# Earlier prefetch of the recurrent-gate weights at the head-to-LRU boundary, with a reordered LRU buffer overlay and relocated waits

A Trainium2 kernel in raw Bass, reviewed for correctness before it was run.

## The reference

~~~python
import jax, jax.numpy as jnp
from jax import lax
import numpy as np
D_MODEL = 1024
BATCH = 1
SEQ = 512
DEPTH = 2
DEC_BATCH = 8
DEC_SEQ = 4
PAST_LEN = 4096
PAGE_SIZE = 128
D_FF = 2816
ML_HEADS = 4
ML_DK = 128
ML_DV = D_MODEL // ML_HEADS
GLA_HEADS = 4
GLA_DK = 128
GLA_DV = D_MODEL // GLA_HEADS
GLA_RANK = 16
GLA_TAU = 16.0
LRU_WIDTH = D_MODEL
LRU_BLOCKS = 8
LRU_BW = LRU_WIDTH // LRU_BLOCKS
LRU_C = 8.0
CONV_W = 4
CHUNK = 64
N_BRANCH = 3
EPS = 1e-6
ML_QK = ML_HEADS * ML_DK
GLA_QK = GLA_HEADS * GLA_DK
SPLITS = (ML_QK, ML_QK, D_MODEL, D_MODEL, 2 * ML_HEADS, GLA_QK, GLA_QK, D_MODEL, D_MODEL, GLA_RANK, LRU_WIDTH, LRU_WIDTH, N_BRANCH * D_MODEL)
D_IN = ML_QK * 2 + D_MODEL * 2 + 2 * ML_HEADS + GLA_QK * 2 + D_MODEL * 2 + GLA_RANK + LRU_WIDTH * 2 + N_BRANCH * D_MODEL
kernel_name = 'hybrid_mlstm_gla_rglru_macaron_step'
F32 = jnp.float32
def _rmsnorm(x, g):
    xf = x.astype(F32)
    y = xf * lax.rsqrt(jnp.mean(xf * xf, axis=-1, keepdims=True) + EPS)
    return (y * g.astype(F32)).astype(x.dtype)
def _swiglu(xn, w_in, w_out):
    gu = xn @ w_in
    g, u = gu[..., :D_FF], gu[..., D_FF:]
    return (jax.nn.silu(g) * u) @ w_out
def _split_cols(a):
    return jnp.split(a, np.cumsum(SPLITS)[:-1].tolist(), axis=-1)
def _heads(a, n):
    B, T, _ = a.shape
    return a.reshape(B, T, n, -1).transpose(0, 2, 1, 3)
def _chunk_len(T):
    return CHUNK if T % CHUNK == 0 else T
def _head_layernorm(h, g):
    B, H, T, d = h.shape
    h = h.transpose(0, 2, 1, 3)
    mu = jnp.mean(h, axis=-1, keepdims=True)
    hc = h - mu
    h = hc * lax.rsqrt(jnp.mean(hc * hc, axis=-1, keepdims=True) + EPS)
    return h.reshape(B, T, H * d) * g.astype(F32)
def _head_rmsnorm(h, g):
    B, H, T, d = h.shape
    h = h.transpose(0, 2, 1, 3)
    h = h * lax.rsqrt(jnp.mean(h * h, axis=-1, keepdims=True) + EPS)
    return h.reshape(B, T, H * d) * g.astype(F32)
def _mlstm(q, k, v, log_i, log_f, C0, n0, m0):
    B, H, T, _ = q.shape
    L = _chunk_len(T)
    nc = T // L
    causal = jnp.tril(jnp.ones((L, L), dtype=bool))
    def to_chunks(a):
        return jnp.moveaxis(a.reshape(B, H, nc, L, *a.shape[3:]), 2, 0)
    def step(carry, inp):
        C, n, m = carry
        qc, kc, vc, ic, fc = inp
        b = jnp.cumsum(fc, axis=-1)
        D = jnp.where(causal, b[..., :, None] - b[..., None, :] + ic[..., None, :], -jnp.inf)
        m_inter = b + m[..., None]
        m_t = jnp.maximum(m_inter, jnp.max(D, axis=-1))
        s_inter = jnp.exp(m_inter - m_t)
        w = jnp.einsum('bhtd,bhsd->bhts', qc, kc) * jnp.exp(D - m_t[..., None])
        num = jnp.einsum('bhts,bhsv->bhtv', w, vc) + s_inter[..., None] * jnp.einsum('bhvd,bhtd->bhtv', C, qc)
        den = jnp.sum(w, axis=-1) + s_inter * jnp.einsum('bhd,bhtd->bht', n, qc)
        h = num / jnp.maximum(jnp.abs(den), jnp.exp(-m_t))[..., None]
        g = b[..., -1:] - b + ic
        m_new = jnp.maximum(b[..., -1] + m, jnp.max(g, axis=-1))
        wk = jnp.exp(g - m_new[..., None])
        decay = jnp.exp(b[..., -1] + m - m_new)
        C_new = decay[..., None, None] * C + jnp.einsum('bhsv,bhsd->bhvd', vc * wk[..., None], kc)
        n_new = decay[..., None] * n + jnp.einsum('bhs,bhsd->bhd', wk, kc)
        return (C_new, n_new, m_new), h
    carry0 = (C0.astype(F32), n0.astype(F32), m0.astype(F32))
    xs = (to_chunks(q), to_chunks(k), to_chunks(v), to_chunks(log_i), to_chunks(log_f))
    (C1, n1, m1), h = lax.scan(step, carry0, xs)
    h = jnp.moveaxis(h, 0, 2).reshape(B, H, T, -1)
    return h, C1, n1, m1
def _gla(q, k, v, log_a, S0):
    B, H, T, _ = q.shape
    L = _chunk_len(T)
    nc = T // L
    causal = jnp.tril(jnp.ones((L, L), dtype=bool))
    def to_chunks(a):
        return jnp.moveaxis(a.reshape(B, H, nc, L, *a.shape[3:]), 2, 0)
    def step(S, inp):
        qc, kc, vc, ac = inp
        b = jnp.cumsum(ac, axis=2)
        diff = jnp.where(causal[:, :, None], b[:, :, :, None, :] - b[:, :, None, :, :], -jnp.inf)
        A = jnp.einsum('bhtd,bhsd,bhtsd->bhts', qc, kc, jnp.exp(diff))
        o = jnp.einsum('bhts,bhsv->bhtv', A, vc) + jnp.einsum('bhtd,bhdv->bhtv', qc * jnp.exp(b), S)
        bL = b[:, :, -1]
        S_new = jnp.exp(bL)[..., None] * S + jnp.einsum('bhsd,bhsv->bhdv', kc * jnp.exp(bL[:, :, None] - b), vc)
        return S_new, o
    xs = (to_chunks(q), to_chunks(k), to_chunks(v), to_chunks(log_a))
    S1, o = lax.scan(step, S0.astype(F32), xs)
    o = jnp.moveaxis(o, 0, 2).reshape(B, H, T, -1)
    return o, S1
def _causal_conv(x, buf, w, b):
    T = x.shape[1]
    xp = jnp.concatenate([buf.astype(x.dtype), x], axis=1)
    y = b + sum(xp[:, j:j + T] * w[j] for j in range(CONV_W))
    return y, xp[:, -(CONV_W - 1):]
def _rglru(xc, w_a, b_a, w_i, b_i, lam, h0, pos):
    B, T, C = xc.shape
    xb = xc.reshape(B, T, LRU_BLOCKS, LRU_BW)
    r = jax.nn.sigmoid(jnp.einsum('btnc,ncd->btnd', xb, w_a.astype(F32)).reshape(B, T, C) + b_a)
    i = jax.nn.sigmoid(jnp.einsum('btnc,ncd->btnd', xb, w_i.astype(F32)).reshape(B, T, C) + b_i)
    log_a = -LRU_C * r * jax.nn.softplus(-lam.astype(F32))
    a = jnp.exp(log_a)
    mult = jnp.sqrt(-jnp.expm1(2.0 * log_a))
    mult = jnp.where((pos == 0)[None, :, None], 1.0, mult)
    u = mult * i * xc
    u = u.at[:, 0].add(a[:, 0] * h0.astype(F32))
    def comb(l, rr):
        return (l[0] * rr[0], rr[0] * l[1] + rr[1])
    _, h = lax.associative_scan(comb, (a, u), axis=1)
    return h, h[:, -1]
def _layer(x, pos, state, p):
    C0, n0, m0, S0, h0, cb0 = state
    B, T, _ = x.shape
    x = x + 0.5 * _swiglu(_rmsnorm(x, p['norm_ffn1']), p['w_ffn1_in'], p['w_ffn1_out'])
    xn = _rmsnorm(x, p['norm_mix'])
    (mq, mk, mv, mo, mg_if, gq, gk, gv, gg, glr, lx, ly, mgate) = _split_cols(xn @ p['w_in'])
    q = _heads(mq, ML_HEADS).astype(F32)
    k = _heads(mk, ML_HEADS).astype(F32) * (ML_DK ** -0.5)
    v = _heads(mv, ML_HEADS).astype(F32)
    gates = mg_if.astype(F32) + p['b_ml_if'].astype(F32)
    log_i = gates[..., :ML_HEADS].transpose(0, 2, 1)
    log_f = jax.nn.log_sigmoid(gates[..., ML_HEADS:]).transpose(0, 2, 1)
    h_ml, C1, n1, m1 = _mlstm(q, k, v, log_i, log_f, C0, n0, m0)
    y_ml = _head_layernorm(h_ml, p['g_ml_norm']) * jax.nn.sigmoid(mo.astype(F32))
    gq_ = _heads(gq, GLA_HEADS).astype(F32) * (GLA_DK ** -0.5)
    gk_ = _heads(gk, GLA_HEADS).astype(F32)
    gv_ = _heads(gv, GLA_HEADS).astype(F32)
    log_a = jax.nn.log_sigmoid((glr @ p['w_gla_lr2']).astype(F32) + p['b_gla_gate'].astype(F32)) / GLA_TAU
    o_gla, S1 = _gla(gq_, gk_, gv_, _heads(log_a, GLA_HEADS), S0)
    y_gla = _head_rmsnorm(o_gla, p['g_gla_norm']) * jax.nn.silu(gg.astype(F32))
    xc, cb1 = _causal_conv(lx, cb0, p['w_conv'], p['b_conv'])
    h_lru, h1 = _rglru(xc.astype(F32), p['w_lru_a'], p['b_lru_a'].astype(F32), p['w_lru_i'], p['b_lru_i'].astype(F32), p['lru_lambda'], h0, pos)
    y_lru = h_lru * jax.nn.gelu(ly.astype(F32))
    gm = jax.nn.sigmoid(mgate.astype(F32)).reshape(B, T, N_BRANCH, D_MODEL)
    merged = gm[:, :, 0] * y_ml + gm[:, :, 1] * y_gla + gm[:, :, 2] * y_lru
    x = x + merged.astype(x.dtype) @ p['w_out']
    x = x + 0.5 * _swiglu(_rmsnorm(x, p['norm_ffn2']), p['w_ffn2_in'], p['w_ffn2_out'])
    return x, (C1, n1, m1, S1, h1, cb1)
def setup_inputs(seed: int = 0) -> dict:
    key = jax.random.key(seed)
    ks = iter(jax.random.split(key, 48))
    def nrm(shape, s):
        return jax.random.normal(next(ks), shape, F32) * s
    Ld = DEPTH
    d = D_MODEL
    u = jax.random.uniform(next(ks), (Ld, LRU_WIDTH), F32, minval=0.9, maxval=0.999)
    sa = u ** (1.0 / LRU_C)
    lam = jnp.log(sa) - jnp.log1p(-sa)
    b_if = jnp.concatenate([nrm((Ld, ML_HEADS), 0.1), jnp.linspace(3.0, 6.0, ML_HEADS, dtype=F32)[None] + nrm((Ld, ML_HEADS), 0.1)], axis=-1)
    return {
        'x_prompt': nrm((BATCH, SEQ, d), 1.0),
        'x_sample': nrm((DEC_BATCH, DEC_SEQ, d), 1.0),
        'state_mlstm_C': nrm((Ld, DEC_BATCH, ML_HEADS, ML_DV, ML_DK), 0.05),
        'state_mlstm_n': jnp.abs(nrm((Ld, DEC_BATCH, ML_HEADS, ML_DK), 0.5)),
        'state_mlstm_m': nrm((Ld, DEC_BATCH, ML_HEADS), 1.0),
        'state_gla_S': nrm((Ld, DEC_BATCH, GLA_HEADS, GLA_DK, GLA_DV), 0.5),
        'state_lru_h': nrm((Ld, DEC_BATCH, LRU_WIDTH), 0.5),
        'state_lru_conv': nrm((Ld, DEC_BATCH, CONV_W - 1, LRU_WIDTH), 1.0),
        'norm_ffn1': 1.0 + nrm((Ld, d), 0.02),
        'w_ffn1_in': nrm((Ld, d, 2 * D_FF), d ** -0.5),
        'w_ffn1_out': nrm((Ld, D_FF, d), D_FF ** -0.5),
        'norm_mix': 1.0 + nrm((Ld, d), 0.02),
        'w_in': nrm((Ld, d, D_IN), d ** -0.5),
        'b_ml_if': b_if,
        'g_ml_norm': 1.0 + nrm((Ld, D_MODEL), 0.02),
        'w_gla_lr2': nrm((Ld, GLA_RANK, GLA_QK), GLA_RANK ** -0.5),
        'b_gla_gate': nrm((Ld, GLA_QK), 0.1),
        'g_gla_norm': 1.0 + nrm((Ld, D_MODEL), 0.02),
        'w_conv': nrm((Ld, CONV_W, LRU_WIDTH), CONV_W ** -0.5),
        'b_conv': nrm((Ld, LRU_WIDTH), 0.02),
        'w_lru_a': nrm((Ld, LRU_BLOCKS, LRU_BW, LRU_BW), LRU_BW ** -0.5),
        'b_lru_a': nrm((Ld, LRU_WIDTH), 0.1),
        'w_lru_i': nrm((Ld, LRU_BLOCKS, LRU_BW, LRU_BW), LRU_BW ** -0.5),
        'b_lru_i': nrm((Ld, LRU_WIDTH), 0.1),
        'lru_lambda': lam,
        'w_out': nrm((Ld, d, d), d ** -0.5),
        'norm_ffn2': 1.0 + nrm((Ld, d), 0.02),
        'w_ffn2_in': nrm((Ld, d, 2 * D_FF), d ** -0.5),
        'w_ffn2_out': nrm((Ld, D_FF, d), D_FF ** -0.5),
        'norm_final': 1.0 + nrm((d,), 0.02),
    }
def reference(x_prompt, x_sample, state_mlstm_C, state_mlstm_n, state_mlstm_m, state_gla_S, state_lru_h, state_lru_conv,
              norm_ffn1, w_ffn1_in, w_ffn1_out, norm_mix, w_in, b_ml_if, g_ml_norm, w_gla_lr2, b_gla_gate, g_gla_norm,
              w_conv, b_conv, w_lru_a, b_lru_a, w_lru_i, b_lru_i, lru_lambda, w_out, norm_ffn2, w_ffn2_in, w_ffn2_out,
              norm_final):
    Bp, Tp, _ = x_prompt.shape
    Ts = x_sample.shape[1]
    pos_p = jnp.arange(Tp)
    pos_s = PAST_LEN + jnp.arange(Ts)
    zero_p = (jnp.zeros((Bp, ML_HEADS, ML_DV, ML_DK), F32), jnp.zeros((Bp, ML_HEADS, ML_DK), F32),
              jnp.zeros((Bp, ML_HEADS), F32), jnp.zeros((Bp, GLA_HEADS, GLA_DK, GLA_DV), F32),
              jnp.zeros((Bp, LRU_WIDTH), F32), jnp.zeros((Bp, CONV_W - 1, LRU_WIDTH), x_prompt.dtype))
    yp, ys = x_prompt, x_sample
    new_p, new_s = [], []
    for l in range(DEPTH):
        p = {'norm_ffn1': norm_ffn1[l], 'w_ffn1_in': w_ffn1_in[l], 'w_ffn1_out': w_ffn1_out[l],
             'norm_mix': norm_mix[l], 'w_in': w_in[l], 'b_ml_if': b_ml_if[l], 'g_ml_norm': g_ml_norm[l],
             'w_gla_lr2': w_gla_lr2[l], 'b_gla_gate': b_gla_gate[l], 'g_gla_norm': g_gla_norm[l],
             'w_conv': w_conv[l], 'b_conv': b_conv[l], 'w_lru_a': w_lru_a[l], 'b_lru_a': b_lru_a[l],
             'w_lru_i': w_lru_i[l], 'b_lru_i': b_lru_i[l], 'lru_lambda': lru_lambda[l], 'w_out': w_out[l],
             'norm_ffn2': norm_ffn2[l], 'w_ffn2_in': w_ffn2_in[l], 'w_ffn2_out': w_ffn2_out[l]}
        yp, st_p = _layer(yp, pos_p, zero_p, p)
        st_in = (state_mlstm_C[l], state_mlstm_n[l], state_mlstm_m[l], state_gla_S[l], state_lru_h[l], state_lru_conv[l])
        ys, st_s = _layer(ys, pos_s, st_in, p)
        new_p.append(st_p)
        new_s.append(st_s)
    y_prompt = _rmsnorm(yp, norm_final)
    y_sample = _rmsnorm(ys, norm_final)
    p_C = jnp.stack([s[0] for s in new_p])
    p_n = jnp.stack([s[1] for s in new_p])
    p_m = jnp.stack([s[2] for s in new_p])
    p_S = jnp.stack([s[3] for s in new_p])
    p_h = jnp.stack([s[4] for s in new_p])
    p_conv = jnp.stack([s[5] for s in new_p])
    s_C = jnp.stack([s[0] for s in new_s])
    s_n = jnp.stack([s[1] for s in new_s])
    s_m = jnp.stack([s[2] for s in new_s])
    s_S = jnp.stack([s[3] for s in new_s])
    s_h = jnp.stack([s[4] for s in new_s])
    s_conv = jnp.stack([s[5] for s in new_s])
    return (y_prompt, y_sample, p_C, p_n, p_m, p_S, p_h, p_conv, s_C, s_n, s_m, s_S, s_h, s_conv)
_drawn_inputs = setup_inputs
def setup_inputs(seed=0):
    import zlib
    import numpy as np
    out = dict(_drawn_inputs(seed))
    spreads = {}
    factors = {'norm_ffn1': 3.041,
     'g_ml_norm': 19.016,
     'g_gla_norm': 18.957,
     'norm_ffn2': 4.892,
     'norm_final': 7.595}
    for name, (base, spread) in spreads.items():
        noise = np.random.default_rng([zlib.crc32(name.encode()), seed]).standard_normal(out[name].shape)
        drawn = base * np.exp(spread * noise) if base else spread * noise
        out[name] = __import__('jax').numpy.asarray(drawn.astype(out[name].dtype))
    for name, factor in factors.items():
        out[name] = (out[name] * factor).astype(out[name].dtype)
    return out
~~~

## The kernel before

This version passed the check below.

Parts that the change does not touch are left out, as marked.

~~~python
from contextlib import ExitStack
import concourse.bass as bass
from concourse import mybir
F32 = mybir.dt.float32
F32R = mybir.dt.float32r
I32 = mybir.dt.int32
ALU = mybir.AluOpType
ACT = mybir.ActivationFunctionType
ds = bass.ds
P = 128
D = 1024
KT = D // P
DEPTH = 2
T = 512
SEQS, TS = 8, 4
NS = SEQS * TS
N = T + NS
HALF = N // 2
FF = 2816
HEADS = 4
DK = 128
DV = D // HEADS
C = 128
NC = T // C
EPS = 1e-6
NEG = -1e30
LEVELS = [64, 32, 16, 8, 4, 2, 1]
NL = len(LEVELS)
SM = DV + P
NLS = 2
G = 32
NIN = sum(h < G for h in LEVELS)
FF_HALVES = [12, 10]
assert sum(FF_HALVES) * P == FF
W_SLOT = 2048
FFN_BLOCKS = sum(FF_HALVES) + 2 * KT
FFN_TILES = 2 * sum(FF_HALVES) + 2 * KT
HEAD_BLOCKS, HEAD_TILES = 4, 8
LRU_BLOCKS, LRU_TILES = 3, 6
MIX_BLOCKS = 2 * HEADS * HEAD_BLOCKS + KT // 2 * LRU_BLOCKS
GATE_TILES = 2
MIX_TILES = GATE_TILES + 2 * HEADS * HEAD_TILES + KT // 2 * LRU_TILES
OUT_BLOCKS, OUT_TILES = KT // 2, KT
BLK_MIX = FFN_BLOCKS
BLK_OUT = BLK_MIX + MIX_BLOCKS
BLK_FFN2 = BLK_OUT + OUT_BLOCKS
LAYER_BLOCKS = BLK_FFN2 + FFN_BLOCKS
TILE_MIX = FFN_TILES
TILE_OUT = TILE_MIX + MIX_TILES
TILE_FFN2 = TILE_OUT + OUT_TILES
LAYER_TILES = TILE_FFN2 + FFN_TILES
V_MIX, V_FFN2, V_NEXT, V_GML, V_GGLA = 0, 8, 16, 24, 32
V_CONV, V_BCONV, V_BA, V_BI, V_LAM, V_BGLA = 40, 72, 80, 88, 96, 104
V_COLS = 108
V_FIRST = DEPTH * V_COLS
V_ALL = V_FIRST + KT
GATE_W = KT * P
STORES = 2 + HEADS * 3 + HEADS * 2 + 4
# ... lines 59 to 79 left out
CONST_LOADS = 19 - SEQS + 2 * (P // G)
def trunk(nc, x_T, w_up1, w_down1, w_mix, w_gates, w_o, w_up2, w_down2, vec, b_if, w_lr2, w_ra, w_ri, consts, level_masks,
          m0, c0, n0, s0, h0, conv0, o_y, o_pc, o_pm, o_ps, o_ph, o_pconv,
          o_sc, o_sn, o_sm, o_ss, o_sh, o_sconv, rows_dram):
    with ExitStack() as ctx:
        def sb(name, shape, dt=F32, where=ctx):
            return where.enter_context(nc.sbuf_tensor(name, shape, dt))
        def sem(name):
            return ctx.enter_context(nc.semaphore(name))
# ... lines 89 to 94 left out
        V = sb("vectors", [P, V_ALL])
# ... lines 96 to 130 left out
        gwh, gwl = (t[:, FF_HALVES[1]:FF_HALVES[0], :].rearrange("p t n -> p (t n)")[:, 0:GATE_W] for t in (hh, hl))
        gs = sb("gs", [P, N], where=ff)
        us = sb("us", [P, N], where=ff)
        sg = sb("sg", [P, N], where=ff)
        hp = sb("hp", [P, N], where=ff)
        gstage = sb("gstage", [P, GATE_W], where=ff)
        ff.close()
        merged = sb("merged", [P, KT, N])
        heads = ExitStack()
        qT = sb("qT", [P, N], where=heads)
        kT = sb("kT", [P, N], where=heads)
        qs = sb("qs", [P, N], where=heads)
        Qm = sb("Qm", [P, SEQS * (NS + TS)], where=heads)
        val = sb("val", [P, NC + 1, DV + 1], where=heads)
        seven = sb("seven", [P, NL, N], where=heads)
        wS = sb("wS", [P, N], where=heads)
        Kw = sb("Kw", [P, NC, P], where=heads)
        tmpv = sb("tmpv", [NS, DV], where=heads)
        Kf = sb("Kf", [P, P], where=heads)
        w1 = sb("w1", [P, 1], where=heads)
        K4 = sb("K4", [P, P], F32R, heads)
        V4 = sb("V4", [P, DV], F32R, heads)
        Kws = sb("Kws", [P, SEQS, P], F32R, heads)
        Cst = sb("Cst", [P, NC, DV + 1], where=heads)
        CS = sb("CS", [P, SEQS, DV], where=heads)
        nS = sb("nS", [P, 2, SEQS], where=heads)
        qn = sb("qn", [P, NS], where=heads)
        hsq = sb("hsq", [P, 2, N], where=heads)
        Hh = sb("Hh", [P, 2, N], where=heads)
        Gm = sb("Gm", [P, 2, N], where=heads)
        tg = sb("tg", [P, N], where=heads)
        cols = sb("cols", [P, (NC + 1) * HEADS], where=heads)
        lr2 = sb("lr2", [P, P], where=heads)
        heads.close()
        lru = ExitStack()
        xc = sb("xc", [P, 2, N], where=lru)
        mh = sb("mh", [P, KT, N], F32R, lru)
        ml = sb("ml", [P, KT, N], F32R, lru)
        ii = sb("ii", [P, 2, N], where=lru)
        tt = sb("tt", [P, 2, N], where=lru)
        hseq = sb("hseq", [P, 2, N], where=lru)
        lyg = sb("lyg", [P, 2, N], where=lru)
        wra = sb("wra", [P, KT // 2, P], where=lru)
        wri = sb("wri", [P, KT // 2, P], where=lru)
        br = sb("br", [P, 2, N], where=lru)
        ph = sb("ph", [P, KT], where=lru)
        sh = sb("sh", [P, KT, SEQS], where=lru)
        pcv = sb("pcv", [P, KT, 3], where=lru)
        scv = sb("scv", [P, KT, SEQS, 3], where=lru)
        lru.close()
        def psum(name, shape):
            return ctx.enter_context(nc.psum_tensor(name, shape, F32))
        pair = [psum("stream_a", [P, 2, 512]), psum("stream_b", [P, 2, 512])]
        Q = psum("mix", [P, 4, 512])
        const_loaded = sem("const_loaded")
        x_loaded = [sem("x_loaded_0"), sem("x_loaded_1")]
        vec_loaded = sem("vec_loaded")
        block_loaded = [sem("block_loaded_0"), sem("block_loaded_1")]
        hi_done = sem("hi_done")
        split_done = sem("split_done")
        tile_done = sem("tile_done")
        tile_free = sem("tile_free")
        silu_done = sem("silu_done")
        h_done = sem("h_done")
        sq_ready = sem("sq_ready")
        first_low = sem("first_low_parts")
        xh_ready = sem("xh_ready")
        acc_ready = sem("acc_ready")
        norm_sum = sem("norm_sum")
        sd_ready = sem("sd_ready")
        c8_in = sem("c8_in")
        gate_loaded = sem("gate_loaded")
        gate_hi = sem("gate_hi")
        gate_split = sem("gate_split")
        gate_in = sem("gate_in")
        gate_ln = sem("gate_ln")
        rows_ready = sem("rows_ready")
        rows_stored = sem("rows_stored")
        root_done = sem("root_done")
        head_samples = sem("head_samples")
        heads_done = sem("heads_done")
        state_stored = sem("state_stored")
        gate_act = sem("gate_act")
        dve_chain, act_chain = sem("dve_chain"), sem("act_chain")
# ... lines 215 to 253 left out
        def _(sp):
# ... lines 255 to 259 left out
            def ffn(L, first, w_up, w_down, gates=False):
                n = L * LAYER_BLOCKS + first
                up = down = 0
                for half, tiles in enumerate(FF_HALVES):
                    if gates and half == 1:
                        sp.dma_start(gstage[:], w_gates[L]).then_inc(gate_loaded, 16)
                    begun = 0
# ... lines 267 to 293 left out
            sp.wait_ge(y_stored, 16 * KT)
            sp.wait_ge(state_stored, 16 * DEPTH * STORES)
        @block.gpsimd
        def _(pool):
# ... lines 298 to 330 left out
        def _(pe):
# ... lines 332 to 338 left out
            def tile(t, slot, k_tiles, width, col, act=(xh, xl), weights=(wh, wl), late=None, fresh=None,
# ... lines 340 to 344 left out
                for k in ks:
                    if late and k >= k_tiles - 2:
                        late(k_tiles - 1 - k)
                    if low is not None:
# ... lines 349 to 379 left out
            def ffn(L, first, first_tile, h_base, norm):
                n = L * LAYER_BLOCKS + first
                t = L * LAYER_TILES + first_tile
                hd = L * (2 * sum(FF_HALVES)) + h_base
                for half, tiles in enumerate(FF_HALVES):
# ... lines 385 to 416 left out
            def pair_block(n, t, j, after_first=None, inside=((), ())):
                block_ready(n)
                for e in range(2):
# ... lines 420 to 424 left out
                    tile(t + e, e, KT, 2 * P, e * P, weights=(wh[:, j], wl[:, j]), ks=range(done, KT))
                    if after_first and e == 0:
                        after_first()
            def gate_block(L):
                pe.wait_ge(const_loaded, 16 * CONST_LOADS)
                pe.wait_ge(gate_split, L + 1)
                tile(L * LAYER_TILES + (TILE_MIX + 1), 1, KT, P, 0, weights=(gwh, gwl), count=GATE_TILES,
                     fresh=L * (3 * KT) + 2 * KT)
                pe.wait_ge(acc_ready, L * (3 * KT) + 2 * KT)
# ... lines 434 to 459 left out
            def mlstm_head(L, i, first=False):
                B = L * HEADS + i
                n = L * LAYER_BLOCKS + i * HEAD_BLOCKS + BLK_MIX
                t = L * LAYER_TILES + i * HEAD_TILES + (TILE_MIX + GATE_TILES)
                taken = L * (8 * HEADS) + i * 4 + 1
                pair_block(n, t, 0)
# ... lines 466 to 469 left out
                pe.wait_ge(tile_free, t + 4)
                pe.wait_ge(root_done, L * (2 * HEADS) + i + 1)
                pe.wait_ge(head_samples, taken)
                for c in range(NC):
# ... lines 474 to 545 left out
            def gla_head(L, i, first=False, last=False):
                B = L * HEADS + i
                n = L * LAYER_BLOCKS + i * HEAD_BLOCKS + (BLK_MIX + HEADS * HEAD_BLOCKS)
                t = L * LAYER_TILES + i * HEAD_TILES + (TILE_MIX + GATE_TILES + HEADS * HEAD_TILES)
                if first:
                    pe.wait_ge(root_done, L * (2 * HEADS) + HEADS + 1 + i)
                    decays(B, 0)
                pair_block(n, t, 0)
# ... lines 554 to 556 left out
                def scores():
                    pe.wait_ge(b_fac, B + 1)
                    pe.wait_ge(root_done, L * (2 * HEADS) + HEADS + 1 + i)
                    for c in range(NC):
                        for l, groups in ((0, (0, 1)), (1, (0, 2))):
# ... lines 562 to 621 left out
                    pe.wait_ge(b_sqs, B + 1)
                    column_sum(hsq[:, 0], 0, b_var)
                    pe.wait_ge(head_samples, taken + 1)
                    sample_updates(2, 3, b_us)
                pair_block(n + 3, t + 6, 1, outputs, ((), ((4, second), (6, third))))
                pe.wait_ge(head_samples, taken + 2)
                sample_updates(3, 2, b_us)
            def lru_pair(L, i, j2):
                pr = L * (KT // 2) + i * 2 + j2
                n = L * LAYER_BLOCKS + i * 6 + (BLK_MIX + 2 * HEADS * HEAD_BLOCKS + 3 * j2)
                t = L * LAYER_TILES + i * 12 + (TILE_MIX + GATE_TILES + 2 * HEADS * HEAD_TILES + 6 * j2)
                def gates(j):
                    if j2 == 0 and j == 0:
                        pe.wait_ge(l_w, L * 64 + i * 32 + 32)
                    pe.wait_ge(l_xc, pr * 2 + (j + 1))
                    pe.wait_ge(l_sig, pr * 2 + (j + 1))
                    for w_, b_ in ((wra, 0), (wri, 2)):
                        for h in range(2):
                            mm = pe.matmul(Q[:, b_ + h, 0:HALF], w_[:, 2 * j2 + j, :], xc[:, j, h * HALF:(h + 1) * HALF],
                                           start=True, stop=True)
                    mm.then_inc(l_ri, 1)
                s0_ = j2 % 2
                pair_block(n, t, s0_)
                pair_block(n + 1, t + 2, 1 - s0_, lambda: gates(0))
                gates(1)
                pair_block(n + 2, t + 4, s0_)
            for L in range(DEPTH):
                ffn(L, 0, 0, 0, L * (3 * KT) + KT)
                gate_block(L)
                mlstm_head(L, 0, first=True)
                with pe.Fori(1, HEADS) as i:
                    mlstm_head(L, i)
                gla_head(L, 0, first=True)
                with pe.Fori(1, HEADS - 1) as i:
                    gla_head(L, i)
                gla_head(L, HEADS - 1, last=True)
                with pe.Fori(0, KT // 4) as i:
                    lru_pair(L, i, 0)
                    lru_pair(L, i, 1)
                with pe.Fori(0, OUT_BLOCKS // 2) as i:
                    for j in range(2):
                        n = L * LAYER_BLOCKS + i * 2 + (BLK_OUT + j)
                        t = L * LAYER_TILES + i * 4 + (TILE_OUT + 2 * j)
                        block_ready(n)
                        for ks in (range(KT - 2), range(KT - 2, KT)) if j == 0 else (range(KT),):
                            for e in range(2):
                                tile(t + e, e, KT, 2 * P, e * P, act=(mh, ml), weights=(wh[:, j], wl[:, j]), ks=ks,
                                     late=lambda left: pe.wait_ge(m_ready, L * KT + (KT - left)))
                ffn(L, BLK_FFN2, TILE_FFN2, sum(FF_HALVES), L * (3 * KT) + 3 * KT)
            pe.wait_ge(acc_ready, DEPTH * 3 * KT + KT)
            norm_squares().then_inc(norm_sum, 1)
        @block.scalar
        def _(act):
            chain = Chain(act, act_chain, init_done)
            act.wait_ge(init_done, 1)
            act.dma_start(stage[:, 0, :], w_up1[0, 0]).then_inc(block_loaded[0], 16)
            for h in range(2):
                part = slice(h * (KT // 2), (h + 1) * (KT // 2))
                act.dma_start(x[:, part, :], x_T[:, part, :]).then_inc(x_loaded[h], 16)
            def ln_1p_exp_neg_abs(dst, src, done):
                chain.link(act.activation(dst, src, ACT.Abs))
                chain.link(act.activation(dst, dst, ACT.Exp, scale=-1.0))
                act.activation(dst, dst, ACT.Ln, bias=one_t[0:dst.shape[0], :]).then_inc(done, 1)
            def split_hi(nh, slot, through, width):
                act.wait_ge(block_loaded[slot], nh * 16 + 16)
                act.wait_ge(tile_done, through + 3)
                act.activation(wh[:, slot, 0:width], stage[:, slot, 0:width], ACT.Copy).then_inc(hi_done, 1)
            def high_part(m, g_col):
                act.activation(xh[:, m, :], x[:, m, :], ACT.Copy, scale=V[:, ds(g_col, 1)]).then_inc(xh_ready, 1)
            act.wait_ge(vec_loaded, 16)
            def first_high(slot):
                act.wait_ge(block_loaded[slot], 16)
                act.activation(wh[:, slot, :], stage[:, slot, :], ACT.Copy).then_inc(hi_done, 1)
# ... lines 695 to 708 left out
            def norm_root(k, tokens_too=False):
# ... lines 710 to 712 left out
                act.activation(halves(sd[:]), banks(Q[:, 0:2]), ACT.Sqrt, bias=eps_t[:],
                               scale=1.0 / D).then_inc(sd_ready, 1)
            def tile_taken(t):
                act.wait_ge(tile_free, t + 3)
            def squares(t, m, g_col, parts=True):
                tile_taken(t)
                if parts:
                    high_part(m, g_col)
                act.activation(sq[:], x[:, m, :], ACT.Square).then_inc(sq_ready, 1)
            def ffn(L, first, first_tile, norm, g_col, gates=False, last=False):
                nh = L * (LAYER_BLOCKS // 2) + first // 2
                t = L * LAYER_TILES + first_tile
                norm_root(norm)
                for half, tiles in enumerate(FF_HALVES):
                    def up(i, width):
                        for j in range(2):
                            tj = i * 4 + (t + 2 * j)
                            tile_taken(tj)
                            act.activation(sg[:], gs[:], ACT.Silu).then_inc(silu_done, 1)
                            split_hi(i + (nh + 1), j, tj + 1, width)
                    with act.Fori(0, tiles // 2 - 1) as i:
                        up(i, 2 * D)
                    up(tiles // 2 - 1, tiles * P)
                    if half == 0 and gates and L == 0:
                        decay_rates()
                    t, nh = t + 2 * tiles, nh + tiles // 2
                    if gates and half == 1:
                        act.wait_ge(gate_loaded, L * 16 + 16)
                        act.wait_ge(tile_done, t - 2 * tiles + 2)
# ... lines 742 to 748 left out
                    with act.Fori(0, KT // 2 - 1) as i:
                        down(i, tiles * P)
                    down(KT // 2 - 1, 0 if last and half == 1 else 2 * D)
                    t, nh = t + KT, nh + KT // 2
            def gate_tiles(t, first_kind=ACT.Sigmoid):
                for v in range(2):
                    if v:
                        yield
                    tile_taken(t + v)
                    act.activation(Gm[:, v, :], tg[:], first_kind).then_inc(gate_act, 1)
                for v in range(2):
                    yield
                    tile_taken(t + 2 + v)
                    act.activation(tg[:], tg[:], ACT.Sigmoid).then_inc(gate_act, 1)
            def head_root():
                act.activation(halves(hsq[:, 1, :]), banks(Q[:, 0:2]), ACT.Sqrt, bias=eps_t[:],
                               scale=1.0 / DV).then_inc(root_done, 1)
            def load_rows(i):
                act.dma_start(RB[:, 0:3, :].rearrange("p a b -> p (a b)"),
                              spread(rows_dram[ds(i, 1), 0:3 * N], 0, P)).then_inc(a_rows, 16)
            def mlstm_head(L, i, first=False, last=False):
                B = L * HEADS + i
                nh = L * (LAYER_BLOCKS // 2) + i * (HEAD_BLOCKS // 2) + BLK_MIX // 2
                t = L * LAYER_TILES + i * HEAD_TILES + (TILE_MIX + GATE_TILES)
                stored = L * (16 * STORES) + i * 48 + 32
                act.wait_ge(a_rows, B * 16 + 16)
                act.activation(SI, RB[:, 1, :], ACT.Exp)
                act.activation(EM, RB[:, 2, :], ACT.Exp).then_inc(a_si, 1)
                act.wait_ge(state_stored, stored)
                act.dma_start(CS[:], c0[L, i]).then_inc(a_cs, 16)
                act.dma_start(nS[:, 0, :], n0[L, i]).then_inc(a_cs, 16)
# ... lines 780 to 793 left out
                act.wait_ge(a_c, B * NC + NC)
                act.dma_start(o_pc[L, i], Cst[:, NC - 1, 0:DV + 1]).then_inc(state_stored, 16)
                act.wait_ge(a_rd, B + 1)
                act.activation(hsq[:, 0, 0:DV], Q[:, 3, 0:DV], ACT.Copy).then_inc(a_rows_read, 1)
# ... lines 798 to 806 left out
                act.wait_ge(head_samples, L * (8 * HEADS) + i * 4 + 5)
                act.dma_start(o_sc[L, i], CS[:]).then_inc(state_stored, 16)
                act.dma_start(o_sn[L, i], nS[:, 1, :]).then_inc(state_stored, 16)
            def log_decays(L, i):
                B = L * HEADS + i
# ... lines 812 to 816 left out
            def gla_head(L, i):
                B = L * HEADS + i
                nh = L * (LAYER_BLOCKS // 2) + i * (HEAD_BLOCKS // 2) + (BLK_MIX + HEADS * HEAD_BLOCKS) // 2
                t = L * LAYER_TILES + i * HEAD_TILES + (TILE_MIX + GATE_TILES + HEADS * HEAD_TILES)
                stored = L * (16 * STORES) + i * 32 + (32 + 48 * HEADS)
                if i == 0:
                    log_decays(L, i)
# ... lines 824 to 829 left out
                act.activation(kh[:], kh[:], ACT.Exp, scale=inv).then_inc(b_exp, 1)
                act.wait_ge(state_stored, stored)
                act.dma_start(CS[:], s0[L, i]).then_inc(b_cs, 16)
                split_hi(nh + 1, 1, t + 3, 2 * D)
# ... lines 834 to 837 left out
                act.wait_ge(b_c, B * NC + NC)
                act.dma_start(o_ps[L, i], Cst[:, NC - 1, 0:DV]).then_inc(state_stored, 16)
                act.wait_ge(b_rd, B + 1)
                act.activation(hsq[:, 0, 0:DV], Q[:, 3, 0:DV], ACT.Copy).then_inc(b_rows_read, 1)
# ... lines 842 to 844 left out
                if i + 1 < HEADS:
                    log_decays(L, i + 1)
                next(gates, None)
                split_hi(nh + 2, 1, t + 7, 2 * D)
                act.wait_ge(b_var, B + 1)
                head_root()
                act.wait_ge(head_samples, L * (8 * HEADS) + i * 4 + (4 * HEADS + 5))
                act.dma_start(o_ss[L, i], CS[:]).then_inc(state_stored, 16)
            def lru_pair(L, i, j2):
                pr = L * (KT // 2) + i * 2 + j2
                nh = L * (LAYER_BLOCKS // 2) + i * LRU_BLOCKS + (BLK_MIX + 2 * HEADS * HEAD_BLOCKS) // 2
                t = L * LAYER_TILES + i * 12 + (TILE_MIX + GATE_TILES + 2 * HEADS * HEAD_TILES + 6 * j2)
                def branch(v):
                    tile_taken(t + 4 + v)
                    act.activation(br[:, v], br[:, v], ACT.Sigmoid).then_inc(l_act, 1)
                def gates(j):
                    k = pr * 2 + j
                    g = L * V_COLS + i * 4 + (2 * j2 + j)
                    act.wait_ge(l_ri, k + 1)
                    if i * 2 + j2:
                        act.wait_ge(m_ready, k - 1)
                    act.activation(halves(rr[:]), banks(Q[:, 0:2]), ACT.Sigmoid, bias=V[:, ds(g + V_BA, 1)])
                    act.activation(halves(ii[:, j]), banks(Q[:, 2:4]), ACT.Sigmoid,
                                   bias=V[:, ds(g + V_BI, 1)]).then_inc(l_sig, 1)
                    act.wait_ge(l_sig, k + 2)
                    c = L * KT + i * 4 + (2 * j2 + j)
                    act.activation(aa[j][:], rr[:], ACT.Exp, scale=c8[:, ds(c, 1)])
                    act.activation(tt[:, j], rr[:], ACT.Tanh, scale=nc8[:, ds(c, 1)]).then_inc(l_at, 1)
                    act.wait_ge(l_min, k + 1)
                    act.activation(tt[:, j], tt[:, j], ACT.Sqrt).then_inc(l_mult, 1)
                def gelu(v):
                    tile_taken(t + 2 + v)
                    act.activation(lyg[:, v, :], lyg[:, v, :], ACT.Gelu_apprx_tanh).then_inc(l_act, 1)
                def split(b):
                    split_hi(nh + (3 * j2 + b) // 2, (3 * j2 + b) % 2, t + 2 * b - 3, 2 * D)
                split(2)
                gates(0)
                gelu(0)
                split(3)
                gates(1)
                gelu(1)
                branch(0)
                branch(1)
                split(4)
            def mix(L):
                norm_root(L * 3 + 1, tokens_too=True)
                chain.restart()
                act.wait_ge(gate_in, L + 1)
                ln_1p_exp_neg_abs(merged[0:HEADS, 6, :], merged[0:HEADS, 5, :], gate_ln)
                split_hi(L * (LAYER_BLOCKS // 2) + BLK_MIX // 2 + 1, 0, L * LAYER_TILES + (TILE_MIX + GATE_TILES + 1), 2 * D)
                act.wait_ge(rows_ready, L + 1)
                act.dma_start(rows_dram, merged[0:HEADS, 0:4, :].rearrange("h a b -> h (a b)")).then_inc(rows_stored, 16)
                act.dma_start(o_pm[L], m_out[:, 0:1]).then_inc(state_stored, 16)
                act.dma_start(o_sm[L], m_out[:, 1:]).then_inc(state_stored, 16)
                act.wait_ge(rows_stored, L * 16 + 16)
                act.dma_start(lr2[64:80, :], w_lr2[L, 0]).then_inc(b_lr, 16)
                load_rows(0)
                mlstm_head(L, 0, first=True)
                with act.Fori(1, HEADS - 1) as i:
                    mlstm_head(L, i)
                mlstm_head(L, HEADS - 1, last=True)
                for i in range(HEADS):
                    if i == HEADS - 1:
                        act.dma_start(h0t[:], h0[L]).then_inc(l_vec, 16)
                        act.dma_start(cv0[:], conv0[L]).then_inc(l_vec, 16)
                    gla_head(L, i)
                act.wait_ge(heads_done, L + 1)
                act.wait_ge(state_stored, L * (16 * STORES) + 16 * (STORES - 4))
                for i in range(KT // 4):
                    act.dma_start(wra[:], w_ra[L, i]).then_inc(l_w, 16)
                    act.dma_start(wri[:], w_ri[L, i]).then_inc(l_w, 16)
                    lru_pair(L, i, 0)
                    lru_pair(L, i, 1)
                act.wait_ge(lru_done, L + 2)
                for dst, src in ((o_ph[L], ph), (o_sh[L], sh), (o_pconv[L], pcv), (o_sconv[L], scv)):
                    act.dma_start(dst, src[:]).then_inc(state_stored, 16)
                with act.Fori(0, OUT_BLOCKS // 2) as i:
                    for j in range(2):
                        t = L * LAYER_TILES + i * 4 + (TILE_OUT + 2 * j)
                        for e in range(2):
                            squares(t + e, i * 4 + 2 * j + e, L * V_COLS + i * 4 + (V_FFN2 + 2 * j + e))
                        split_hi(L * (LAYER_BLOCKS // 2) + i + (BLK_OUT // 2 + 1), j, t + 1, 2 * D)
            for L in range(DEPTH):
                ffn(L, 0, 0, L * 3, L * V_COLS + V_MIX, gates=True)
                mix(L)
                ffn(L, BLK_FFN2, TILE_FFN2, L * 3 + 2, L * V_COLS + V_NEXT, last=L == DEPTH - 1)
            chain.end()
            act.activation(sdT[:], sdT[:], ACT.Sqrt)
            norm_root(3 * DEPTH)
        @block.vector
        def _(dve):
            chain = Chain(dve, dve_chain, init_done)
            link = chain.link
            tt_, ts_, stt = dve.tensor_tensor, dve.tensor_scalar, dve.scalar_tensor_tensor
            rs2 = halves(rstd[:])
            def tile_ready(t):
                dve.wait_ge(tile_done, t + 3)
            def take(t, slot, dst, scale=None):
                tile_ready(t)
                if scale is None:
                    ins = tt_(halves(dst), banks(pair[slot]), rs2, ALU.mult)
                else:
                    ins = stt(halves(dst), banks(pair[slot]), scale, rs2, ALU.mult, ALU.mult)
                ins.then_inc(tile_free, 1)
# ... lines 949 to 976 left out
            def ffn(L, first, first_tile, h_base, norm, g_col, gates=False, last=False):
                n = L * LAYER_BLOCKS + first
                t = L * LAYER_TILES + first_tile
                hd = L * (2 * sum(FF_HALVES)) + h_base
                reciprocal_norm(norm)
                for half, tiles in enumerate(FF_HALVES):
# ... lines 983 to 997 left out
                    up(tiles // 2 - 1, tiles * P)
                    if half == 0 and gates and L == 0:
                        decay_rates()
                    n, t, hd = n + tiles, t + 2 * tiles, hd + tiles
                    if gates and half == 1:
                        dve.wait_ge(gate_hi, L + 1)
                        tt_(gwl, gstage[:], gwh.bitcast(F32), ALU.subtract).then_inc(gate_split, 1)
# ... lines 1005 to 1014 left out
                    with dve.Fori(0, KT // 2 - 1) as i:
                        down(i, tiles * P)
                    down(KT // 2 - 1, 0 if last and half == 1 else 2 * D)
                    n, t = n + KT, t + KT
            dve.memset(t8[:], 0.0).then_inc(tile_free, 2)
            dve.wait_ge(tile_free, 2)
            dve.memset(t8[:], 0.0).then_inc(root_done, 1)
            dve.wait_ge(root_done, 1)
            dve.memset(t8[:], 0.0).then_inc(head_samples, 1)
            dve.wait_ge(head_samples, 1)
# ... lines 1025 to 1054 left out
            def gate_rows(L):
                R = [merged[0:HEADS, r, :] for r in range(KT)]
                link(tt_(R[5], raw[32:32 + HEADS], rstd[32:32 + HEADS], ALU.mult))
                ts_(R[5], R[5], bif[:, ds(L, 1), 1], None, ALU.add).then_inc(gate_in, 1)
                link(tt_(R[4], raw[0:HEADS], rstd[0:HEADS], ALU.mult))
                take(L * LAYER_TILES + (TILE_MIX + GATE_TILES), 0, qT[:])
                link(ts_(R[4], R[4], bif[:, ds(L, 1), 0], None, ALU.add))
                link(tt_(glr, raw[64:80], rstd[64:80], ALU.mult))
# ... lines 1063 to 1083 left out
                dve.tensor_copy(m_out[:, 1:], R[7][:, T + TS - 1:N:TS]).then_inc(rows_ready, 1)
                take(L * LAYER_TILES + (TILE_MIX + GATE_TILES + 1), 1, kT[:], DK ** -0.5)
                split_lo(L * LAYER_BLOCKS + BLK_MIX + 2, 0, 2 * D)
            def take_values(t):
# ... lines 1088 to 1147 left out
            def invert_root(number):
                dve.wait_ge(root_done, number + 2)
                link(dve.reciprocal(hsq[:, 1, :], hsq[:, 1, :]))
            def merge_head(i, first, done=None):
# ... lines 1152 to 1162 left out
            def mlstm_head(L, i, first=False):
                B = L * HEADS + i
                number = L * (2 * HEADS) + i
                n = L * LAYER_BLOCKS + i * HEAD_BLOCKS + BLK_MIX
                t = L * LAYER_TILES + i * HEAD_TILES + (TILE_MIX + GATE_TILES)
                acts = L * (8 * HEADS) + i * 4
                gcol = L * V_COLS + i * 2 + V_GML
# ... lines 1170 to 1251 left out
            def gla_head(L, i, first=False, last=False):
                B = L * HEADS + i
                number = L * (2 * HEADS) + i + HEADS
                n = L * LAYER_BLOCKS + i * HEAD_BLOCKS + (BLK_MIX + HEADS * HEAD_BLOCKS)
                t = L * LAYER_TILES + i * HEAD_TILES + (TILE_MIX + GATE_TILES + HEADS * HEAD_TILES)
                acts = L * (8 * HEADS) + i * 4 + 4 * HEADS
                gcol = L * V_COLS + i * 2 + V_GGLA
# ... lines 1259 to 1356 left out
                link(tt_(Hh[:], Hh[:], Gm[:], ALU.mult))
            def lru_x(L, i, j2, j):
                t = L * LAYER_TILES + i * 12 + (TILE_MIX + GATE_TILES + 2 * HEADS * HEAD_TILES + 6 * j2)
                tile_ready(t + j)
                tt_(lxp[:, j, 3:3 + HALF], pair[j][:, 0, 0:HALF], rstd[:, 0:HALF], ALU.mult)
# ... lines 1362 to 1365 left out
                dve.wait_ge(tile_free, t + (j + 3))
            def lru_pair(L, i, j2, before):
                pr = L * (KT // 2) + i * 2 + j2
                n = L * LAYER_BLOCKS + i * (2 * LRU_BLOCKS) + (BLK_MIX + 2 * HEADS * HEAD_BLOCKS + LRU_BLOCKS * j2)
                t = L * LAYER_TILES + i * 12 + (TILE_MIX + GATE_TILES + 2 * HEADS * HEAD_TILES + 6 * j2)
                chain.restart()
                def at(j):
                    return i * 4 + (2 * j2 + j)
                def take_x(j):
                    if j:
                        lru_x(L, i, j2, j)
                    dve.wait_ge(l_vec, L * 32 + 32)
                    link(dve.tensor_copy(lxs[:, j, :, 0:3], cv0[:, at(j), :, :]))
                def conv(j):
                    col = L * V_COLS + i * 4 + (2 * j2 + j)
                    xs = xc[:, j, T:N].rearrange("p (s t) -> p s t", t=TS)
                    w = [V[:, ds(col + (V_CONV + KT * a), 1)] for a in range(4)]
# ... lines 1383 to 1413 left out
                def split(b):
                    split_lo(n + b, (3 * j2 + b) % 2, 2 * D)
                take_x(0)
                conv(0)
# ... lines 1418 to 1422 left out
                take_y(0)
                last = i * 2 + j2 == KT // 2 - 1
                def merge(v):
                    dve.wait_ge(l_act, pr * 4 + (3 + v))
# ... lines 1427 to 1443 left out
                else:
                    lru_x(L, i + j2, 1 - j2, 0)
                split(4)
                return merge
            def mix(L):
                dve.memset(t8[:], 0.0).then_inc(tile_free, 1)
                dve.wait_ge(tile_free, L * LAYER_TILES + (TILE_MIX + 3))
                tile_ready(L * LAYER_TILES + (TILE_MIX + 1))
                dve.tensor_copy(halves(raw[0:80]), banks(pair[1])[0:80]).then_inc(tile_free, 1)
                dve.wait_ge(tile_free, L * LAYER_TILES + (TILE_MIX + 4))
                chain.restart()
                link(dve.memset(val[:, :, DV:DV + 1], 1.0))
# ... lines 1456 to 1475 left out
                def merge_last_head(v):
                    if v == 0:
                        invert_root(L * (2 * HEADS) + (2 * HEADS - 1))
                        merge_head(HEADS - 1, False, heads_done)
                        dve.wait_ge(heads_done, L + 1)
                merge = merge_last_head
                for i in range(KT // 4):
                    for j2 in range(2):
                        merge = lru_pair(L, i, j2, merge)
                dve.memset(t8[:], 0.0).then_inc(lru_done, 1)
                dve.wait_ge(lru_done, L + 2)
                clear_acc()
                with dve.Fori(0, OUT_BLOCKS // 2) as i:
                    chain.restart()
                    for j in range(2):
                        for e in range(2):
                            m = i * 4 + (2 * j + e)
                            residual(L * LAYER_TILES + TILE_OUT + m, e, m, 1.0)
                            prepare(m, L * V_COLS + V_FFN2 + m, L * (3 * KT) + 2 * KT + m)
                        split_lo(L * LAYER_BLOCKS + i * 2 + (BLK_OUT + 2 + j), j, 2 * D)
                dve.wait_ge(state_stored, L * (16 * STORES) + 16 * STORES)
            for L in range(DEPTH):
                ffn(L, 0, 0, 0, L * 3, L * V_COLS + V_MIX, gates=True)
# ... lines 1499 to 1577 left out
_OUTS = {
# ... lines 1579 to 1583 left out
def kernel(**inputs):
# ... lines 1585 to 1590 left out
    for name, v in _layout(inputs).items():
        arrays[f"in_{name}"] = v
        args[name] = nc.dram_tensor(f"in_{name}", v.shape, mb.dt.from_np(v.dtype), kind="ExternalInput").ap()
    for name, shape in _OUTS.items():
        args[name] = nc.dram_tensor(f"out_{name}", shape, mb.dt.float32, kind="ExternalOutput").ap()
    args["rows_dram"] = nc.dram_tensor("rows_scratch", (HEADS, 4 * N), mb.dt.float32, kind="Internal").ap()
# ... lines 1597 to 1612 left out
~~~

## The change

The RG-LRU gate matrices `wra` and `wri` used to lie over head buffers that stay live until the last GLA head is merged, so their load waited for `heads_done` and for every head state store. The change places them directly after `xc`, over `qs`, `Qm` and the start of `val`, which are dead once the first LRU tile has been produced and taken. The load then starts at that point, and the scalar engine prepares the next weight block before it waits for the merge and the stores. The tensor engine gets its own wait on the last head's root, because the weight load no longer implies it.

~~~diff
--- before.py
+++ after.py
@@ -163,16 +163,16 @@
         lr2 = sb("lr2", [P, P], where=heads)
         heads.close()
         lru = ExitStack()
         xc = sb("xc", [P, 2, N], where=lru)
+        wra = sb("wra", [P, KT // 2, P], where=lru)
+        wri = sb("wri", [P, KT // 2, P], where=lru)
         mh = sb("mh", [P, KT, N], F32R, lru)
         ml = sb("ml", [P, KT, N], F32R, lru)
         ii = sb("ii", [P, 2, N], where=lru)
         tt = sb("tt", [P, 2, N], where=lru)
         hseq = sb("hseq", [P, 2, N], where=lru)
         lyg = sb("lyg", [P, 2, N], where=lru)
-        wra = sb("wra", [P, KT // 2, P], where=lru)
-        wri = sb("wri", [P, KT // 2, P], where=lru)
         br = sb("br", [P, 2, N], where=lru)
         ph = sb("ph", [P, KT], where=lru)
         sh = sb("sh", [P, KT, SEQS], where=lru)
         pcv = sb("pcv", [P, KT, 3], where=lru)
@@ -654,8 +654,9 @@
                 gla_head(L, 0, first=True)
                 with pe.Fori(1, HEADS - 1) as i:
                     gla_head(L, i)
                 gla_head(L, HEADS - 1, last=True)
+                pe.wait_ge(root_done, (L + 1) * (2 * HEADS) + 1)
                 with pe.Fori(0, KT // 4) as i:
                     lru_pair(L, i, 0)
                     lru_pair(L, i, 1)
                 with pe.Fori(0, OUT_BLOCKS // 2) as i:
@@ -877,8 +878,11 @@
                     act.activation(lyg[:, v, :], lyg[:, v, :], ACT.Gelu_apprx_tanh).then_inc(l_act, 1)
                 def split(b):
                     split_hi(nh + (3 * j2 + b) // 2, (3 * j2 + b) % 2, t + 2 * b - 3, 2 * D)
                 split(2)
+                if i == 0 and j2 == 0:
+                    act.wait_ge(heads_done, L + 1)
+                    act.wait_ge(state_stored, L * (16 * STORES) + 16 * (STORES - 4))
                 gates(0)
                 gelu(0)
                 split(3)
                 gates(1)
@@ -907,10 +911,9 @@
                     if i == HEADS - 1:
                         act.dma_start(h0t[:], h0[L]).then_inc(l_vec, 16)
                         act.dma_start(cv0[:], conv0[L]).then_inc(l_vec, 16)
                     gla_head(L, i)
-                act.wait_ge(heads_done, L + 1)
-                act.wait_ge(state_stored, L * (16 * STORES) + 16 * (STORES - 4))
+                tile_taken(L * LAYER_TILES + (TILE_MIX + GATE_TILES + 2 * HEADS * HEAD_TILES))
                 for i in range(KT // 4):
                     act.dma_start(wra[:], w_ra[L, i]).then_inc(l_w, 16)
                     act.dma_start(wri[:], w_ri[L, i]).then_inc(l_w, 16)
                     lru_pair(L, i, 0)
~~~

## The check

The check is the build for the chip, then a run in the instruction-level simulator with its race detector on. The run must end, and the outputs must be finite and agree with the reference within bounds. The ways it can end:

A. it passes
B. a data race: two accesses to the same memory (SBUF, PSUM or DRAM) that nothing orders, a PSUM bank conflict among them
C. a semaphore race: a wait that different increments can meet, or an increment or clear that is not ordered with a wait and can change what the wait sees
D. deadlock or hang: instructions wait on each other for ever, whether the build finds the cycle, the simulator stops, or the run times out
E. NaN or inf turns up in an output or on the way
F. wrong values: finite, but they differ from the reference by more than the check allows
G. a read of memory that was never written or still holds another tile's data, or an access out of bounds
H. the build refuses the kernel: no space, an operand or instruction that the hardware rules do not allow, or a check of the builder such as low-precision accumulation
I. the chip stops the program with an error

## The review, before the run

**Overlay.** Offsets are in 4-byte words from the start of the heads region, without padding.
- Heads: `qs` 1088–1632, `Qm` 1632–1920, `val` 1920–3205, `Cst` 9862–10890, `CS` 10890–12938, `hsq` 12986–14074, `Hh` 14074–15162, `Gm` 15162–16250.
- LRU after the change: `wra` 1088–1600, `wri` 1600–2112, `mh` 2112–6464, `ml` 6464–10816, `ii` 10816–11904, `tt` 11904–12992, `hseq` 12992–14080, `lyg` 14080–15168.
- `br` and everything after it stay at 15168 and up. The total size is unchanged, so space is not at risk.

**The early DMA into `wra`/`wri` (least trusted).**
- It lands on `qs`, `Qm` and `val[:, 0, 0:192]`.
- ACT issues it after `tile_taken` for the first LRU tile, meaning `tile_free >= t + 3`. DVE raises that in `lru_x` after `tile_ready(t)`.
- PE produces that tile after every matmul of the last GLA head, `outputs` and `sample_updates(3, 2, b_us)` included. Its reads are therefore complete.
- DVE writes these buffers only before PE reads them, and there is no next head to prepare.

**PSUM `Q`.** `gates(0)` on PE writes all four banks. It used to inherit order from `heads_done` through `l_w`.
- Banks 0–1 are read by ACT in `head_root`. The new wait is `(L + 1) * (2 * HEADS) + 1`, which is 9 and then 17. `root_done` starts at 1 and gains 8 per layer, so this is exactly the last root and agrees with `invert_root`'s `number + 2`.
- Banks 2–3 hold the last sample update, read by DVE. ACT waits for `head_samples` at L·32+33, the final count, before the `o_ss` store and hence before the `wra` DMA. `l_w` still carries that order to PE.

**Deadlock.**
- The last `head_root` needs `b_var`, gate tiles taken through t+7, and `tile_done` through t+7. PE and DVE finish these before the first LRU tile, because tiles are produced and taken in order.
- The first LRU tile uses block n, whose high part is split inside the last GLA head. It does not need `split(2)`.
- `split(2)` waits for `block_loaded` and for tiles t and t+1, which PE produces before `gates(0)`.
- `heads_done` previously came while ACT was blocked even earlier, so DVE needs nothing from ACT beyond that point.

**Moved LRU buffers.**
- `ii` and `tt` cover the end of `Cst`, `CS`, `nS`, `qn` and a few words of `hsq`. ACT first writes them in `gates(0)`, now after both moved waits. The `state_stored` count of 16·22 covers all head stores.
- `ml` now covers most of `Cst`, which a store reads. The merge that fills it waits for `l_act` at `pr * 4 + (3 + v)`, and ACT raises that after its `state_stored` wait.
- `lyg` now covers `Hh`. DVE writes it in `take_y(0)`, and the last merge must already precede that. The old `lyg` (13056–14144) covered `hsq[:, 1]`, which that merge reads. The merge also ends with `dve.wait_ge(heads_done, L + 1)`.
- `hseq` covers `hsq`. It is a later DVE result in the same chain.

**Reuse across trips and layers.**
- The i = 1 load of `wra` follows ACT's `l_ri` wait for the previous pair, as before.
- The `l_w` thresholds `L * 64 + i * 32 + 32` still require both DMAs.
- `Qm` and `val` were already overwritten each layer by the old `mh`, so the head code already had to prepare them again. The ones column of `val` is visibly set in `mix`.

**Other.**
- `i == 0 and j2 == 0` is legal because ACT's pair loop is a Python `range`.
- `split(2)` touches only `stage` and `wh`, which are guarded by `block_loaded` and `tile_done`.
- Arithmetic, shapes and dtypes do not change.

The residual doubt is an unseen late use of `qs`, `Qm` or `val` in omitted lines, or an omitted scratch use of a moved buffer.

A 0.86, B 0.07, C 0.01, D 0.03, E 0.005, F 0.015, G 0.005, H 0.003, I 0.002

Forecast: A

## The result

The version passed the check.

## An earlier try

An earlier version of this change failed with a data race:

~~~text
PsumBankConflict: PSUM bank conflict (core 0): PE WRITE(mix) and the earlier Activation READ(mix) both use PSUM bank 4, partitions 0-31, and nothing orders them: the earlier instruction is Activation instruction #298 and engine PE is only synchronized with Activation instructions through #297. Two engines may not access one 2048-byte PSUM bank within the same 32-partition quadrant at the same time, reads included and whether or not their bytes overlap (here partitions 0-127 on Activation and 0-127 on PE): the bank is one single-ported RAM per partition and the hardware does not arbitrate. On trn2 the NEFF runs to completion and NRT reports TRAINIUM_NC_ERROR_TYPE_PSUM_COLLISION (NRT_EXEC_COMPLETED_WITH_ERR, code 1004), a colliding read can return corrupted data and a colliding Activation or DVE write is mostly dropped; measured for every pairing of a PE write, an Activation read or write and a DVE read or write in one block, clean across quadrants and across banks. Order the two with a semaphore wait, or put them on different banks. (neuron-cc's scheduler fences such pairs, in a pass concourse does not run; Tile serializes the accesses to each PSUM bank.)
[cut]
~~~

From that version to this one:

~~~diff
--- before.py
+++ after.py
@@ -649,18 +649,19 @@
                 ffn(L, 0, 0, 0, L * (3 * KT) + KT)
                 gate_block(L)
                 mlstm_head(L, 0, first=True)
                 with pe.Fori(1, HEADS) as i:
                     mlstm_head(L, i)
                 gla_head(L, 0, first=True)
                 with pe.Fori(1, HEADS - 1) as i:
                     gla_head(L, i)
                 gla_head(L, HEADS - 1, last=True)
+                pe.wait_ge(root_done, (L + 1) * (2 * HEADS) + 1)
                 with pe.Fori(0, KT // 4) as i:
                     lru_pair(L, i, 0)
                     lru_pair(L, i, 1)
                 with pe.Fori(0, OUT_BLOCKS // 2) as i:
                     for j in range(2):
                         n = L * LAYER_BLOCKS + i * 2 + (BLK_OUT + j)
                         t = L * LAYER_TILES + i * 4 + (TILE_OUT + 2 * j)
                         block_ready(n)
                         for ks in (range(KT - 2), range(KT - 2, KT)) if j == 0 else (range(KT),):
~~~

## Which parts matter

Each of these was run through the same check:

- the change without its part at lines 658 to 658 (from `with pe.Fori(0, KT // 4) as i:`) of the kernel before: failed with a data race ("PsumBankConflict: PSUM bank conflict (core 0): PE WRITE(mix) and the earlier Activation READ(mix) both use PSUM bank 4, partitions 0-31, and nothing orders them: the earlier instruction is Activation instruction #298 and engine PE is only synchronized with Activation instructions through #297. Two engines may not access one 2048-byte PSUM bank within the same 32-partition quadrant at the same time, reads included and whether or not their bytes overlap (here partitions 0-127 on Activation and 0-127 on PE): the bank is one single-ported RAM per partition a")
- the change without its part at lines 881 to 881 (from `gates(0)`) of the kernel before: passed the check
- the change without its part at lines 911 to 912 (from `act.wait_ge(heads_done, L + 1)`) of the kernel before: passed the check

## Why

The run reported no conflict at any exposed place. The partial runs isolate one needed wait, at the PSUM hand-over on banks 0–1; code and arithmetic carry the rest.

**PSUM `mix`, banks 0–1.** This is the place that broke.
- `head_root` on ACT reads `banks(Q[:, 0:2])`. The first `gates(0)` on PE writes `Q[:, b_ + h, 0:HALF]`.
- In the old kernel ACT waited for `heads_done` before it issued the `wra` load. DVE reaches `heads_done` only after `invert_root`, which waits on `root_done`. PE's wait on `l_w` therefore implied that the root had completed.
- The change issues the load after `tile_taken`, which shows that DVE took a tile but not that the root was read. ACT has passed `head_root` in program order by then, but issuing a later DMA is not completion of the earlier read.
- The earlier try without the PE wait, and the run with that part left out, both failed. The message names a PE write against an Activation read on bank 4. The two `pair` tensors hold four banks, so bank 4 is the first bank of `mix`.
- `pe.wait_ge(root_done, (L + 1) * (2 * HEADS) + 1)` closes it. `root_done` begins at 1 and gains 8 per layer, so the wait is for 9 and then 17, the last root of each layer.
- A slip of one would give 8. The last GLA head already waits for that value: `L * (2 * HEADS) + HEADS + 1 + i` with i = 3. By count it would protect nothing (not run).

**The early DMA and its destination.**
- `wra` and `wri` now lie at words 1088–2112 of the heads region, over `qs`, `Qm` and the start of `val`.
- The first LRU tile follows all matmuls of the last head in PE order, and `tile_taken` follows that tile.
- At the old place, words 14144–15168, they lay over `Hh`. By the description of the change, the last head's merge can still need those buffers at that time, so an early load there could hit live data (not run; offsets taken without padding; the merge's lines are omitted).
- The run that kept the old waits at lines 911–912 also passed. The new layout therefore passes the check with the old order too.

**PSUM `mix`, banks 2–3.** ACT waits `head_samples` at `L * (8 * HEADS) + i * 4 + (4 * HEADS + 5)`, 33 for the last head of layer 0, before the `o_ss` store. The `wra` load follows, and PE waits on it through `l_w`. No run isolates this.

**`ii`, `tt` and `ml` over `Cst` and `CS`.** The change puts the waits on `heads_done` and `state_stored` before the first `gates(0)` on ACT. They look like the guard against overwriting a state store in flight. The run without them passed, so the check does not need them: something else ordered the accesses, or the detector saw no conflict. The printed lines do not say which.

**No deadlock.** The first LRU tile needs nothing that ACT does after its new wait, because its weight block is split inside the last GLA head. PE's new wait needs only `head_root`, which precedes ACT's wait on that tile.

**Not settled.** No run removed `tile_taken` while leaving the old waits out, or undid the layout alone. Whether `tile_taken` is necessary is therefore open. Late uses of `qs`, `Qm` or `val` in omitted lines are excluded only by the pass. No timing is shown, so any gain in speed is open.

## On a chip

The PSUM page of the Trainium skill states that the chip does not arbitrate two engines on one bank and quadrant, so the order that `root_done` gives matters there as it does in the simulator. The Trainium skill's page on ScalarE says that functions such as `Sqrt` come from tables with an error of some ULPs. Nothing shown gives a run or a time on a chip.

## The review in hindsight

The forecast was right. The deciding step was the count for `Q`: the review saw that `gates(0)` "used to inherit order from `heads_done` through `l_w`" and worked the new wait out as 9 and 17, "exactly the last root". The earlier try and the run with that part left out confirm that the check needs this wait.

One argument holds for the code as written, but the check did not depend on it. For the moved buffers the review rested on "ACT first writes them in `gates(0)`, now after both moved waits", and for `ml` on ACT's `state_stored` wait. The order it describes is in the code, but the run without these two waits passed, so the check is clean without them as well. The review did not ask whether `l_ri`, `head_samples` or DVE's own waits already gave the order. The missing lines limit how far that could be taken.

It placed the least trust in the early DMA into `wra` and `wri`. The place that had failed in an earlier version was the PSUM hand-over, which the review checked second.

## What to carry to other kernels

When a wait is moved or relaxed, list what other engines inherited from it through later semaphores, and give each lost order its own wait. Here a weight-load semaphore had been carrying a PSUM hand-over between PE and ACT, and that broke as soon as the load moved earlier. A DMA issued after a read in an engine's program order does not show that the read has completed. Work out the new threshold from the semaphore's starting value and its increments per layer, and compare it with the waits already present, because one count too low can be no wait at all.
